# A change to a kernel

A Trainium2 kernel in raw Bass. Each change is traced through the code before it is run; then its result is given, and at the end why.

## The inputs

From the reference program:

~~~python
D_MODEL = 1024
BATCH = 1
SEQ = 512
DEPTH = 1
HEAD_DIM = 64
SWA_Q_HEADS = 8
SWA_KV_HEADS = 2
SWA_WINDOW = 128
FOX_HEADS = 8
BLOCK = 128
ROPE_THETA = 10000.0
N_EXPERTS = 32
TOP_K = 4
D_FF_EXPERT = D_MODEL
SWIGLU_LIMIT = 7.0
SWIGLU_ALPHA = 1.702
EPS = 1e-6
NEG = -1e30
ATTN_SCALE = HEAD_DIM ** -0.5
SWA_Q_W = SWA_Q_HEADS * HEAD_DIM
SWA_KV_W = SWA_KV_HEADS * HEAD_DIM
FOX_W = FOX_HEADS * HEAD_DIM
IN_SPLITS = (SWA_Q_W, SWA_KV_W, SWA_KV_W, FOX_W, FOX_W, FOX_W, FOX_HEADS, 2 * D_MODEL)
IN_W = SWA_Q_W + 2 * SWA_KV_W + 3 * FOX_W + FOX_HEADS + 2 * D_MODEL
kernel_name = "hybrid_swa_sink_fox_moe_block"
_drawn_inputs = setup_inputs
def setup_inputs(seed: int = 0) -> dict:
    key = jax.random.key(seed)
    ks = jax.random.split(key, 24)
    f32 = jnp.float32
    def nrm(k, shape, scale):
        return jax.random.normal(k, shape, f32) * scale
    L = DEPTH
    return {
        "x": nrm(ks[0], (BATCH, SEQ, D_MODEL), 1.0),
        "positions": (jnp.arange(SEQ, dtype=jnp.int32)[None, :]
                      + jax.random.randint(ks[1], (BATCH, 1), 0, 4096, dtype=jnp.int32)),
        "norm1_g": 1.0 + nrm(ks[2], (L, D_MODEL), 0.02),
        "w_in": nrm(ks[3], (L, D_MODEL, IN_W), D_MODEL ** -0.5),
        "b_forget": 3.0 + nrm(ks[4], (L, FOX_HEADS), 0.5),
        "b_gate": nrm(ks[5], (L, 2 * D_MODEL), 0.02),
        "q_norm_swa": 1.0 + nrm(ks[6], (L, HEAD_DIM), 0.02),
        "k_norm_swa": 1.0 + nrm(ks[7], (L, HEAD_DIM), 0.02),
        "sinks": nrm(ks[8], (L, SWA_Q_HEADS), 0.5),
        "q_norm_fox": 1.0 + nrm(ks[9], (L, HEAD_DIM), 0.02),
        "k_norm_fox": 1.0 + nrm(ks[10], (L, HEAD_DIM), 0.02),
        "w_o_swa": nrm(ks[11], (L, SWA_Q_W, D_MODEL), SWA_Q_W ** -0.5),
        "w_o_fox": nrm(ks[12], (L, FOX_W, D_MODEL), FOX_W ** -0.5),
        "w_out": nrm(ks[13], (L, D_MODEL, D_MODEL), D_MODEL ** -0.5),
        "norm2_g": 1.0 + nrm(ks[14], (L, D_MODEL), 0.02),
        "w_router": nrm(ks[15], (L, D_MODEL, N_EXPERTS), D_MODEL ** -0.5),
        "b_router": nrm(ks[16], (L, N_EXPERTS), 0.01),
        "w_gate_up": nrm(ks[17], (L, N_EXPERTS, D_MODEL, 2 * D_FF_EXPERT), D_MODEL ** -0.5),
        "b_gate_up": nrm(ks[18], (L, N_EXPERTS, 2 * D_FF_EXPERT), 0.01),
        "w_down": nrm(ks[19], (L, N_EXPERTS, D_FF_EXPERT, D_MODEL), D_FF_EXPERT ** -0.5),
        "b_down": nrm(ks[20], (L, N_EXPERTS, D_MODEL), 0.01),
    }
def setup_inputs(seed=0):
    import zlib
    import numpy as np
    out = dict(_drawn_inputs(seed))
    spreads = {}
    factors = {'b_gate': 4.408,
     'q_norm_swa': 3.457,
     'k_norm_swa': 3.969,
     'sinks': 31.057,
     'k_norm_fox': 3.563,
     'b_gate_up': 8.0,
     'b_down': 8.0}
    for name, (base, spread) in spreads.items():
        noise = np.random.default_rng([zlib.crc32(name.encode()), seed]).standard_normal(out[name].shape)
        drawn = base * np.exp(spread * noise) if base else spread * noise
        out[name] = __import__('jax').numpy.asarray(drawn.astype(out[name].dtype))
    for name, factor in factors.items():
        out[name] = (out[name] * factor).astype(out[name].dtype)
    return out
~~~

## The kernel

This version passes the check below. Parts that the changes do not touch are left out, as marked.

~~~python
from contextlib import ExitStack
import numpy as np
import concourse.bass as bass
from concourse import mybir
F32 = mybir.dt.float32
F32R = mybir.dt.float32r
BF16 = mybir.dt.bfloat16
I32 = mybir.dt.int32
ALU = mybir.AluOpType
ACT = mybir.ActivationFunctionType
AX = mybir.AxisListType
P = 128
HD = 64
ROPE_THETA = 10000.0
TOP_K = 4
LIMIT = 7.0
ALPHA = 1.702
EPS = 1e-6
NEG = -1e30
SCALE = HD ** -0.5
GW = 256
SLOTS = 96
MAGIC = 12582912.0
TWO_PI = 2.0 * np.pi
# ... lines 25 to 27 left out
def bc(ap, axis, n):
    new = ap.unsqueeze(axis)
    shape = list(new.shape)
    shape[axis] = n
    return new.broadcast_to(shape)
def hybrid_block(nc, x, positions, norm1_g, w_in, b_forget, b_gate, q_norm_swa, k_norm_swa, sinks,
                 q_norm_fox, k_norm_fox, w_o_swa, w_o_fox, w_out, norm2_g, w_router, b_router,
                 w_gate_up, b_gate_up, w_down, b_down, out):
    T, D = x.shape[1:]
    NB, KD = T // P, D // P
    HF = b_forget.shape[1]
    HQ = sinks.shape[1]
    QW, FW = HQ * HD, HF * HD
    KV = (w_in.shape[2] - QW - 3 * FW - HF - 2 * D) // (2 * HD)
    KVW = KV * HD
    QKV = QW + 2 * KVW + 3 * FW
    E, F = w_gate_up.shape[1], w_down.shape[2]
    F2 = 2 * F
    assert (NB, KD, HQ, HF, KV, E, F, QKV) == (4, 8, 8, 8, 2, 32, 1024, 2304)
    KA, VA, QF = QW, QW + KVW, QW + 2 * KVW
    KF, VF = QF + FW, QF + 2 * FW
    FL, GATE = QKV, QKV + HF
    SWA_H, FOX_H = HQ + KV, 2 * HF
    N_QKV, N_GATE, N_O, N_OUT = QKV // GW, 2 * D // GW, D // GW, D // GW
    G_GATE, G_O = N_QKV, N_QKV + N_GATE
    G_OUT = G_O + N_O
    G_END = G_OUT + N_OUT
    MAX_EXTRA = T * TOP_K // SLOTS
    LEVELS = -(-T // SLOTS) - 1
    ITEMS = E + MAX_EXTRA + 1
    N_AT, LAST_AT = 63, 62
# ... lines 59 to 63 left out
    with ExitStack() as ctx:
# ... lines 65 to 67 left out
            def __init__(self, size):
                self.start, self.end = Region.top, Region.top + size
                self.at = self.start
                Region.top = self.end
                assert self.end <= nc.sbuf_usable_end, (self.end, nc.sbuf_usable_end)
            def rewind(self, offset=0):
                self.at = self.start + offset
            def put(self, name, shape, dt=F32):
                size = int(np.prod(shape[1:])) * (2 if dt == BF16 else 4)
                t = nc.alloc_sbuf_tensor_at(name, shape, dt, offset=self.at)
                self.at += (size + 31) // 32 * 32
                assert self.at <= self.end, (name, self.at - self.end)
                return t
        K = 1024
# ... lines 82 to 96 left out
        gu_head = hold.put("gu_head", [P, 6, F2])
# ... lines 98 to 111 left out
        x_tok = xreg.put("x_tok", [P, NB, D])
# ... lines 113 to 137 left out
        aT = r2.put("aT", [P, KD, SLOTS])
        r2.at -= KD * SLOTS * 4
        aT_l = r2.put("aT_l", [P, KD, SLOTS], F32R)
# ... lines 141 to 167 left out
        aT_h = work.put("aT_h", [P, KD, SLOTS], F32R)
# ... lines 169 to 171 left out
        HN = SWA_H + FOX_H
# ... lines 173 to 197 left out
        bf_bc = const.put("bf_bc", [P, HF])
        sink_bc = const.put("sink_bc", [P, HQ])
        sink8 = const.put("sink8", [P, HQ])
        brt = const.put("brt", [P, E])
        w_rt = const.put("w_rt", [P, KD, E])
        g_sw = const.put("g_sw", [P, 2, HD])
        g_fx = const.put("g_fx", [P, 2])
        pos_i = const.put("pos_i", [P, NB], I32)
# ... lines 206 to 225 left out
        items = r2.put("items", [1, 64], I32)
# ... lines 227 to 235 left out
        ps = ctx.enter_context(nc.psum_tensor("ps", [P, 8, 512], F32))
# ... lines 237 to 239 left out
        h2_dram = nc.dram_tensor("h2_dram", (T, D), F32, kind="Internal").ap()
        acc_dram = nc.dram_tensor("acc_dram", (T + SLOTS, D), F32, kind="Internal").ap()
        BIG = 8.0 * T
# ... lines 243 to 248 left out
        w_dn_v = w_down.rearrange("l e (j k p) n -> (l e) j p k n", p=P, k=2)
        def sem(name):
            return ctx.enter_context(nc.semaphore(name))
        x_in = [sem(f"x_in{c}") for c in range(NB)]
        rows_in, small_in, wfl_in = sem("rows_in"), sem("small_in"), sem("wfl_in")
        stage_in = [sem("stage_in0"), sem("stage_in1")]
        b_dn_in = sem("b_dn_in")
        gu_in = [sem(f"gu_in{k}") for k in range(KD)]
        dn_in = [sem(f"dn_in{j}") for j in range(4)]
        pool_step, dve_step = sem("pool_step"), sem("dve_step")
        consts, ident_done, squared = sem("consts"), sem("ident_done"), sem("squared")
        var_ready, rstd_ready, hn_ready = sem("var_ready"), sem("rstd_ready"), sem("hn_ready")
        hT_ps, hT_hi, hT_ready = sem("hT_ps"), sem("hT_hi"), sem("hT_ready")
        rows_ps, vcol_ready, bgu_ready = sem("rows_ps"), sem("vcol_ready"), sem("bgu_ready")
        split_hi, split_lo = sem("split_hi"), sem("split_lo")
        group_done, group_out = sem("group_done"), sem("group_out")
# ... lines 265 to 283 left out
        bdn_ps, bdn_out, acc_set = sem("bdn_ps"), sem("bdn_out"), sem("acc_set")
        items_ready, zero_ready = sem("items_ready"), sem("zero_ready")
        sel_ready, list_ps, idx_ready, xg_in = sem("sel_ready"), sem("list_ps"), sem("idx_ready"), sem("xg_in")
        xT_ps, xT_ready = sem("xT_ps"), sem("xT_ready")
        gu_used = [sem(f"gu_used{k}") for k in range(KD)]
        g_biased, gu_out, g_ready, u_ready = sem("g_biased"), sem("gu_out"), sem("g_ready"), sem("u_ready")
        sig_ready, gs_ready, a_whole = sem("sig_ready"), sem("gs_ready"), sem("a_whole")
        a_hi, a_ready = sem("a_hi"), sem("a_ready")
# ... lines 292 to 295 left out
        dn_used = [sem(f"dn_used{j}") for j in range(4)]
        idx_s_ready, added, turn = sem("idx_s_ready"), sem("added"), sem("turn")
        y_ready, y_free = sem("y_ready"), sem("y_free")
        out_done = sem("out_done")
        def gu_chunk(k):
            return gu_head[:, k, :] if k < 6 else gu_tail[:, k - 6, :]
        def split_columns(chunk):
            return chunk.rearrange("p (a b n) -> p a b n", a=2, b=2)[:, :, 1, :]
        def gu_low(k):
            return split_columns(gu_head_l[:, k, :] if k < 6 else gu_tail_l[:, k - 6, :])
        units = [(c, b, h) for c in range(NB) for b in (0, 1) for h in range(8)]
        NU = len(units)
        QKT = [(s, j) for s in range(4) for j in range((HQ // 2, KV, HF // 2, HF // 2)[s])]
        QKT_BANK = (4, 5, 2, 3)
        def width(n):
            c, fox, _ = units[n]
            return (c + 1) * P if fox else min(c + 1, 2) * P
        block = ctx.enter_context(nc.Block())
        @block.sync
        def _(sp):
            for c in range(NB):
                sp.dma_start(x_tok[:, c, :], x_v[:, c, :]).then_inc(x_in[c], 16)
            for g in range(G_END):
                if g >= 2:
                    sp.wait_ge(split_lo, g - 1)
                dst, s = st_w[:, g % 2], stage_in[g % 2]
                if g < G_O:
                    c0 = g * GW if g < G_GATE else GATE + (g - G_GATE) * GW
                    sp.dma_start(dst, w_in_v[:, :, c0:c0 + GW]).then_inc(s, 16)
                elif g < G_OUT:
                    c0 = (g - G_O) * GW
                    sp.dma_start(dst[:, 0:4], w_oa_v[:, :, c0:c0 + GW]).then_inc(s, 16)
                    sp.dma_start(dst[:, 4:8], w_ob_v[:, :, c0:c0 + GW]).then_inc(s, 16)
                else:
                    c0 = (g - G_OUT) * GW
                    sp.dma_start(dst, w_out_v[:, :, c0:c0 + GW]).then_inc(s, 16)
                if g == 0:
                    sp.dma_start(wfl[:, :, 0:HF], w_in_v[:, :, FL:FL + HF]).then_inc(wfl_in, 16)
            def load_gu(e, k):
                src = w_gu_v[e, k] if isinstance(e, int) else w_gu_v[bass.ds(e, 1), k].rearrange("a p n -> (a p) n")
                sp.dma_start(gu_chunk(k), src).then_inc(gu_in[k], 16)
            def load_dn(e, j):
                src = w_dn_v[e, j] if isinstance(e, int) else w_dn_v[bass.ds(e, 1), j].rearrange("a p k n -> (a p) k n")
                sp.dma_start(wdn[:, j, :, :], src).then_inc(dn_in[j], 16)
            sp.wait_ge(m_sum, KD)
            for k in range(6):
                load_gu(0, k)
            sp.wait_ge(split_lo, G_END)
            for k in range(6, KD):
                load_gu(0, k)
            sp.wait_ge(group_done, G_END)
            for j in range(4):
                load_dn(0, j)
            for c in range(NB):
                sp.dma_start(b_dn[c * E:(c + 1) * E, :], b_down[0]).then_inc(b_dn_in, 16)
            for c in range(NB):
                sp.wait_ge(h2_ready, c + 1)
                sp.dma_start(h2_dram[c * P:(c + 1) * P, :], h2n[:, c, :]).then_inc(h2_stored, 16)
            for k in range(KD):
                sp.wait_ge(gu_used[k], 1)
                load_gu(1, k)
            sp.wait_ge(items_ready, 1)
            last = sp.value_load(items[0:1, LAST_AT:LAST_AT + 1], min_val=E - 1, max_val=E + MAX_EXTRA - 1)
            with sp.Fori(1, last) as i:
                e1 = sp.value_load(items[0:1, bass.ds(i + 1, 1)], min_val=0, max_val=E - 1)
                e = sp.value_load(items[0:1, bass.ds(i, 1)], min_val=0, max_val=E - 1)
                for k in range(KD):
                    sp.wait_ge(gu_used[k], i + 1)
                    load_gu(e1, k)
                for j in range(4):
                    sp.wait_ge(dn_used[j], i)
                    load_dn(e, j)
            e = sp.value_load(items[0:1, bass.ds(last, 1)], min_val=0, max_val=E - 1)
            for j in range(4):
                sp.wait_ge(dn_used[j], last)
                load_dn(e, j)
            sp.wait_ge(y_free, last + 2)
            sp.dma_start(out[0], acc_dram[0:T, :]).then_inc(out_done, 16)
            sp.wait_ge(out_done, 16)
        @block.gpsimd
        def _(pool):
            steps = [0]
            def then(ins):
                steps[0] += 1
                ins.then_inc(pool_step, 1)
                pool.wait_ge(pool_step, steps[0])
# ... lines 382 to 423 left out
            def gather():
                g.indirect_dma_start(out=xg[:, :], out_offset=None, in_=h2_dram[:, :],
                                     in_offset=bass.IndirectOffsetOnAxis(ap=idx_g[:, :], axis=0)).then_inc(xg_in, 16)
            def add_rows(n, column):
                pool.wait_ge(consts, 1)
                pool.wait_ge(y_ready, n + 1)
                g.tensor_copy(idx_s[:, :], idx_all[:, column]).then_inc(idx_s_ready, 1)
                pool.wait_ge(acc_set, 32)
                pool.wait_ge(idx_s_ready, n)
                g.indirect_dma_start(out=acc_dram[:, :],
                                     out_offset=bass.IndirectOffsetOnAxis(ap=idx_s[:, :], axis=0),
                                     in_=ysb[:, :], in_offset=None, compute_op=ALU.add).then_inc(added, 16)
                pool.wait_ge(added, n * 16)
                pool.sem_inc(y_free, 1)
# ... lines 438 to 454 left out
        def _(act):
            sc = nc.scalar
            act.dma_start(vec_rows[0:8, :], norm1_g[0].rearrange("(r c) -> r c", c=P)).then_inc(rows_in, 16)
            act.dma_start(vec_rows[8:16, :], norm2_g[0].rearrange("(r c) -> r c", c=P)).then_inc(rows_in, 16)
            act.dma_start(vec_rows[16:32, :], b_gate[0].rearrange("(r c) -> r c", c=P)).then_inc(rows_in, 16)
            act.dma_start(bgu_rows[:, :], b_gate_up[0]).then_inc(rows_in, 16)
            act.dma_start(bf_bc[:, :], b_forget[0].partition_broadcast(P)).then_inc(small_in, 16)
            act.dma_start(sink_bc[:, :], sinks[0].partition_broadcast(P)).then_inc(small_in, 16)
            act.dma_start(brt[:, :], b_router[0].partition_broadcast(P)).then_inc(small_in, 16)
            act.dma_start(g_sw[:, 0, :], q_norm_swa[0].partition_broadcast(P)).then_inc(small_in, 16)
            act.dma_start(g_sw[:, 1, :], k_norm_swa[0].partition_broadcast(P)).then_inc(small_in, 16)
            act.dma_start(w_rt[:, :, :], w_router[0].rearrange("(k p) e -> p k e", p=P)).then_inc(small_in, 16)
            with nc.allow_non_contiguous_dma(reason="a few hundred words onto partitions"):
                act.dma_start(pos_i[:, :], positions[0].rearrange("(c p) -> p c", p=P)).then_inc(small_in, 16)
                for a, w in enumerate((q_norm_fox, k_norm_fox)):
                    for half in (0, 1):
                        act.dma_start(g_fx[half * HD:(half + 1) * HD, a:a + 1],
                                      w[0].rearrange("(d o) -> d o", o=1)).then_inc(small_in, 16)
            for c in range(NB):
                act.wait_ge(x_in[c], 16)
                sc.activation(hn_tok[:, c, :], x_tok[:, c, :], ACT.Square,
                              accum_out=ssq[:, 0, c:c + 1]).then_inc(squared, 1)
            def split_high(g):
                act.wait_ge(stage_in[g % 2], stage_waits[g])
                if g >= 2:
                    act.wait_ge(group_done, g - 1)
                sc.copy(st_h[:, g % 2], st_w[:, g % 2]).then_inc(split_hi, 1)
# ... lines 482 to 552 left out
            def keep_odd(k):
                act.wait_ge(h2T_ps, k + 1)
                sc.activation(h2T[:, k, :], ps[:, 5, :], ACT.Identity,
                              scale=vcol[:, 8 + k:9 + k]).then_inc(h2T_out[1], 1)
# ... lines 557 to 575 left out
            def sigmoid(i, first=False):
                act.wait_ge(g_ready, i + 1)
                if not first:
                    act.wait_ge(gs_ready, i)
                sc.activation(act_s[:, :, :], act_g[:, :, :], ACT.Sigmoid, scale=ALPHA).then_inc(sig_ready, 1)
            def down_high(n, js=range(4)):
                for j in js:
                    act.wait_ge(consts, 1)
                    act.wait_ge(dn_in[j], n * 16)
                    sc.copy(wdn_h[:, j], wdn[:, j]).then_inc(dn_hi, 1)
            def act_high(i):
                act.wait_ge(a_whole, i + 1)
                sc.copy(aT_h[:, :, :], aT[:, :, :]).then_inc(a_hi, 1)
            def gate_up_high(n, ks):
                for k in ks:
                    act.wait_ge(consts, 1)
                    act.wait_ge(gu_in[k], n * 16 + 16)
                    if k < 4:
                        act.wait_ge(gu_used[k + 4], n)
                    else:
                        act.wait_ge(gu_used[k - 4], n + 1)
                    sc.copy(gu_hi[:, k % 4], split_columns(gu_chunk(k))).then_inc(gu_hi_done, 1)
            def rows_high(n):
                act.wait_ge(xT_ready, n + 1)
                sc.copy(xT_h[:, :, :], xT[:, :, :]).then_inc(xT_hi, 1)
            def keep_rows(i):
                act.wait_ge(rows_done, i)
                for half in (0, 1):
                    sc.copy(gu_tok[:, half, :], ps[0:SLOTS, 1 + 2 * half, :]).then_inc(rows_kept, 1)
            def weigh(n, column):
                act.wait_ge(consts, 1)
                act.wait_ge(dn_used[3], n)
                act.wait_ge(y_free, n)
                sc.activation(ysb[:, :].rearrange("p (b n) -> p b n", b=2), ps[0:SLOTS, 4:6, :], ACT.Identity,
                              scale=gate_all[:, column]).then_inc(y_ready, 1)
            act.wait_ge(bdn_out, 8)
            act.dma_start(acc_dram[0:T, :].rearrange("(c p) d -> p c d", p=P), x_tok[:, :, :]).then_inc(acc_set, 16)
            act.wait_ge(zero_ready, 1)
            act.dma_start(acc_dram[T:T + SLOTS, :], zero_rows[:, :]).then_inc(acc_set, 16)
# ... lines 615 to 622 left out
            def act_item(i, ahead=True):
                for j in range(4):
                    down_high(i, (j,))
                    gate_up_high(i, (4 + j,))
                keep_rows(i)
                if ahead:
                    rows_high(i + 1)
                    gate_up_high(i + 1, range(4))
                sigmoid(i)
                act_high(i)
                weigh(i, bass.ds(i - 1, 1))
            last = act.value_load(items[0:1, LAST_AT:LAST_AT + 1], min_val=E - 1, max_val=E + MAX_EXTRA - 1)
            with act.Fori(1, last) as i:
                act_item(i)
            act_item(last, ahead=False)
            n_items = act.value_load(items[0:1, N_AT:N_AT + 1], min_val=E, max_val=E + MAX_EXTRA)
            down_high(n_items)
            weigh(n_items, bass.ds(n_items - 1, 1))
        @block.vector
        def _(dve):
            v = nc.vector
            steps = [0]
            def then(ins):
                steps[0] += 1
                ins.then_inc(dve_step, 1)
                dve.wait_ge(dve_step, steps[0])
            def split_low(g):
                dve.wait_ge(split_hi, g + 1)
                v.tensor_tensor(st_l[:, g % 2], st_w[:, g % 2], st_h[:, g % 2].bitcast(F32),
                                ALU.subtract).then_inc(split_lo, 1)
            dve.wait_ge(squared, NB)
            v.tensor_scalar(ssq[:, 0, :], ssq[:, 0, :], 1.0 / D, EPS, ALU.mult, ALU.add).then_inc(var_ready, 1)
# ... lines 655 to 657 left out
            for c in range(NB):
                v.tensor_scalar(hn_tok[:, c, :], x_tok[:, c, :], rstd[:, 0, c:c + 1], None, ALU.mult).then_inc(hn_ready, 1)
            split_low(0)
            dve.wait_ge(vcol_ready, 1)
            for k in range(KD):
                dve.wait_ge(hT_hi, k + 1)
                v.scalar_tensor_tensor(out=hT_l[:, k, :], in0=ps[:, k % 4, :], scalar=vcol[:, k:k + 1],
                                       in1=hT_h[:, k, :].bitcast(F32), op0=ALU.mult,
                                       op1=ALU.subtract).then_inc(hT_ready, 1)
            split_low(1)
            dve.wait_ge(wfl_hi, 1)
            v.tensor_tensor(wfl_hl[:, :, 32:64], wfl[:, :, :], wfl_hl[:, :, 0:32].bitcast(F32),
                            ALU.subtract).then_inc(wfl_ready, 1)
            dve.wait_ge(rows_ps, 2)
            v.tensor_copy(bgu[:, :, :].rearrange("p e j -> p j e"),
                          ps[:, 7, :].rearrange("p (j e) -> p j e", e=E)).then_inc(bgu_ready, 1)
            dve.wait_ge(consts, 1)
            dve.wait_ge(small_in, 16 * 11)
            then(v.tensor_copy(pos_f[:, :], pos_i[:, :]))
            then(v.tensor_tensor(ang[:, :, :], bc(pos_f[:, :], 2, HD // 2), bc(inv[:, :], 1, NB), ALU.mult))
# ... lines 678 to 752 left out
            def finish_block(u):
                c, b = u // 2, u % 2
                dve.wait_ge(probs, 8 * u + 8)
                sums = den[:, 8 * u:8 * u + 8]
                if b == 0:
                    dve.wait_ge(snk_exp, c + 1)
                    then(v.tensor_tensor(sums, sums, snk[:, :], ALU.add))
                then(v.reciprocal(rden[:, 8 * u:8 * u + 8], sums))
                dve.wait_ge(pv_done, 8 * u + 8)
                v.tensor_tensor(o_tok[:, c, b * QW:(b + 1) * QW].rearrange("p (h d) -> p h d", d=HD),
                                ps[:, 6 + b, :].rearrange("p (h d) -> p h d", d=HD),
                                bc(rden[:, 8 * u:8 * u + 8], 2, HD), ALU.mult).then_inc(o_out, 1)
# ... lines 765 to 790 left out
            def merge_low(j):
                dve.wait_ge(m_hi, j + 1)
                v.tensor_tensor(mT_l[:, j, :], merge_s[:, j % 2, :], mT_h[:, j, :].bitcast(F32),
                                ALU.subtract).then_inc(m_ready, 1)
# ... lines 795 to 814 left out
            def keep_even(k):
                dve.wait_ge(h2T_ps, k + 1)
                v.tensor_scalar(h2T[:, k, :], ps[:, 4, :], vcol[:, 8 + k:9 + k], None, ALU.mult).then_inc(h2T_out[0], 1)
# ... lines 818 to 869 left out
            def pick(i, first=False):
                if not first:
                    dve.wait_ge(list_ps, i)
                for c in range(NB):
                    ins = v.tensor_scalar(sel[:, c, :], iota_f[:, 0:SLOTS],
                                          slot_tab[:, c, i:i + 1] if isinstance(i, int) else slot_tab[:, c, bass.ds(i, 1)],
                                          None, ALU.is_equal)
                ins.then_inc(sel_ready, 1)
            def index(i, first=False):
                col = slice(i, i + 1) if isinstance(i, int) else bass.ds(i, 1)
                dve.wait_ge(list_ps, i + 1)
                if not first:
                    dve.wait_ge(xg_in, i * 16)
                v.tensor_scalar(idx_g[:, :], list_v[:, 0:1], BIG, float(T - 1), ALU.add, ALU.min)
                v.tensor_scalar(idx_all[:, col], list_v[:, 0:1], BIG, spare[0:SLOTS, :], ALU.add, ALU.min)
                v.tensor_copy(gate_all[:, col], list_v[:, 1:2]).then_inc(idx_ready, 1)
            def move_rows(i, first=False):
                dve.wait_ge(xT_ps, i + 1)
                if not first:
                    dve.wait_ge(gu_used[KD - 1], i)
                v.tensor_tensor(xT[:, :, :], xT_ps_v, bc(vcol[:, 8:8 + KD], 2, SLOTS), ALU.mult).then_inc(xT_ready, 1)
            def rows_low(n):
                dve.wait_ge(xT_hi, n)
                v.tensor_tensor(xT_l[:, :, :], xT[:, :, :], xT_h[:, :, :].bitcast(F32), ALU.subtract).then_inc(xT_split, 1)
            def gate_up_low(n, ks):
                for k in ks:
                    dve.wait_ge(gu_hi_done, n * KD + (k + 1))
                    v.tensor_tensor(gu_low(k), split_columns(gu_chunk(k)), gu_hi[:, k % 4].bitcast(F32),
                                    ALU.subtract).then_inc(gu_split, 1)
            def activate(i, e, first=False, ahead=True):
                at = bgu[:, e, :] if isinstance(e, int) else bgu[:, bass.ds(e, 1), :].rearrange("p a j -> p (a j)")
                if not first:
                    dve.wait_ge(a_ready, i)
                if first:
                    dve.wait_ge(gu_used[KD - 1], 1)
                else:
                    dve.wait_ge(gu_turned, i)
# ... lines 907 to 917 left out
                dve.wait_ge(gs_ready, i + 1)
                dve.wait_ge(u_ready, i + 1)
                if not first:
                    dve.wait_ge(dn_used[3], i)
                v.scalar_tensor_tensor(out=aT[:, :, :], in0=act_u[:, :, :], scalar=1.0, in1=act_g[:, :, :],
                                       op0=ALU.add, op1=ALU.mult).then_inc(a_whole, 1)
                dve.wait_ge(a_hi, i + 1)
                v.tensor_tensor(aT_l[:, :, :], aT[:, :, :], aT_h[:, :, :].bitcast(F32),
                                ALU.subtract).then_inc(a_ready, 1)
            def down_low(n, js=range(4)):
                for j in js:
                    dve.wait_ge(dn_hi, n * 4 + (j + 1))
                    v.tensor_tensor(wdn_l[:, j], wdn[:, j], wdn_h[:, j].bitcast(F32),
                                    ALU.subtract).then_inc(dn_lo, 1)
            pick(0, first=True)
            index(0, first=True)
            then(v.tensor_scalar(ext[:, :], cnt[:, :], float(SLOTS), None, ALU.is_gt))
            for j in range(2, LEVELS + 1):
                then(v.scalar_tensor_tensor(out=ext[:, :], in0=cnt[:, :], scalar=float(SLOTS * j), in1=ext[:, :],
                                            op0=ALU.is_gt, op1=ALU.add))
            then(v.tensor_tensor_scan(ext_in[:, :], ext[:, :], zeros[:, 0:E], 0.0, ALU.add, ALU.add))
            v.tensor_tensor(ext_ex[:, :], ext_in[:, :], ext[:, :], ALU.subtract)
            number = iota_f[:, 0:MAX_EXTRA]
# ... lines 941 to 948 left out
            then(v.tensor_scalar(items_f[:, N_AT:N_AT + 1], ext_in[0:1, E - 1:E], float(E), None, ALU.add))
            v.tensor_copy(items[:, :], items_f[:, :]).then_inc(items_ready, 1)
            move_rows(0, first=True)
            pick(1)
# ... lines 953 to 957 left out
            for c in range(NB):
                then(v.tensor_tensor(onehot_t[:, :, :], onehot[:, :, :], bc(r_gt[:, c, :], 1, MAX_EXTRA), ALU.mult))
                then(v.tensor_reduce(row_tab[:, c, E:E + MAX_EXTRA, 1], onehot_t[:, :, :], AX.X, ALU.add))
                then(v.tensor_tensor(onehot_t[:, :, :], onehot[:, :, :], bc(slot_tab[:, c, 0:E], 1, MAX_EXTRA), ALU.mult))
                then(v.tensor_reduce(slot_tab[:, c, E:E + MAX_EXTRA], onehot_t[:, :, :], AX.X, ALU.add))
                then(v.tensor_tensor(slot_tab[:, c, E:E + MAX_EXTRA], slot_tab[:, c, E:E + MAX_EXTRA], item_b[:, :],
                                     ALU.subtract))
                for m in (2 * c, 2 * c + 1):
                    n0 = m % 2 * 512
                    dve.wait_ge(bdn_ps, m + 1)
                    v.tensor_tensor(x_tok[:, c, n0:n0 + 512], x_tok[:, c, n0:n0 + 512], ps[:, 4 + m % 2, :],
                                    ALU.add).then_inc(bdn_out, 1)
            dve.sem_inc(gu_split, KD)
            dve.sem_inc(dn_lo, 4)
            move_rows(1)
            activate(0, 0, first=True)
            dve.wait_ge(bdn_out, 8)
            v.memset(need[:, 0:1], 0.0).then_inc(y_ready, 1)
            def dve_item(i, ahead=True):
                e = dve.value_load(items[0:1, bass.ds(i, 1)], min_val=0, max_val=E - 1)
                pick(i + 1)
                for j in range(4):
                    down_low(i, (j,))
                    gate_up_low(i, (4 + j,))
                    if j == 1:
                        index(i + 1)
                move_rows(i + 1)
                activate(i, e, ahead=ahead)
            last = dve.value_load(items[0:1, LAST_AT:LAST_AT + 1], min_val=E - 1, max_val=E + MAX_EXTRA - 1)
            with dve.Fori(1, last) as i:
                dve_item(i)
            dve_item(last, ahead=False)
            n_items = dve.value_load(items[0:1, N_AT:N_AT + 1], min_val=E, max_val=E + MAX_EXTRA)
            down_low(n_items)
        @block.tensor
        def _(pe):
            pe.wait_ge(ident_done, 1)
            pe.wait_ge(rows_in, 64)
            pe.transpose(ps[:, 6, 0:32], vec_rows[:, :], ident[0:32, 0:32]).then_inc(rows_ps, 1)
            for j in range(2 * KD):
# ... lines 998 to 1007 left out
            def rows_times_group(dst, xh, xl, wh, wl, waits):
                n = xh.shape[1]
                for k in range(n):
                    if waits:
                        pe.wait_ge(m_ready, k + 1)
                    pe.matmul(dst, xh[:, k], wh[:, k], start=(k == 0), stop=False)
                    pe.matmul(dst, xh[:, k], wl[:, k], start=False, stop=False)
                    ins = pe.matmul(dst, xl[:, k], wh[:, k], start=False, stop=(k == n - 1))
                return ins
            def group_times_rows(dst, wh, wl, xh, xl):
                n = wh.shape[1]
                for k in range(n):
                    pe.matmul(dst, wh[:, k], xh[:, k], start=(k == 0), stop=False)
                    pe.matmul(dst, wh[:, k], xl[:, k], start=False, stop=False)
                    ins = pe.matmul(dst, wl[:, k], xh[:, k], start=False, stop=(k == n - 1))
                return ins
            def token_group(bank, buffer, xh, xl, waits=False):
                for c in range(NB):
                    dst = ps[:, bank + c // 2, c % 2 * GW:(c % 2 + 1) * GW]
                    s = slice(c * P, (c + 1) * P)
                    ins = rows_times_group(dst, xh[:, :, s], xl[:, :, s], st_h[:, buffer], st_l[:, buffer],
                                           waits and c == 0)
                ins.then_inc(group_done, 1)
            pe.wait_ge(hT_ready, KD)
# ... lines 1032 to 1053 left out
            def gate_group(b):
                for d in (0, 1):
                    s = slice(d * P, (d + 1) * P)
                    ins = group_times_rows(ps[:, 2 * b + d, :], st_h[:, b, :, s], st_l[:, b, :, s], hT_h, hT_l)
                ins.then_inc(group_done, 1)
# ... lines 1059 to 1096 left out
            def unit_transposes(n):
                pe.wait_ge(probs, n + 1)
                if n >= 2:
                    pe.wait_ge(pT_ready, n - 1)
                for kb in range(width(n) // P):
                    ins = pe.transpose(ps[:, 4 + n % 2, kb * P:(kb + 1) * P], p_sb[:, n % 3, kb * P:(kb + 1) * P], ident[:, :])
                ins.then_inc(pT_ps, 1)
            def unit_values(n):
                c, fox, h = units[n]
                u, nk = n // 8, width(n) // P
                pe.wait_ge(pT_ready, n + 1)
                if n % 8 == 0 and u >= 2:
                    pe.wait_ge(o_out, u - 1)
                v0 = VF + h * HD if fox else VA + h // (HQ // KV) * HD
                for kb in range(nk):
                    ins = pe.matmul(ps[:, 6 + fox, h * HD:(h + 1) * HD], pT_sb[:, n % 2, kb * P:(kb + 1) * P],
                                    tok[:, c + 1 - nk + kb, v0:v0 + HD], start=(kb == 0), stop=(kb == nk - 1))
                ins.then_inc(pv_done, 1)
# ... lines 1115 to 1144 left out
            def turn_x1(m):
                pe.wait_ge(x1_ready, m + 1)
                for k in (2 * m, 2 * m + 1):
                    if k >= 2:
                        pe.wait_ge(h2T_out[k % 2], k // 2)
                    for c in range(NB):
                        ins = pe.transpose(ps[:, 4 + k % 2, c * P:(c + 1) * P], x_tok[:, c, k * P:(k + 1) * P], ident[:, :])
                    ins.then_inc(h2T_ps, 1)
            def route(m):
                for k in (2 * m, 2 * m + 1):
                    pe.wait_ge(h2T_out[k % 2], k // 2 + 1)
                    for c in range(NB):
                        ins_logits[0] = pe.matmul(ps[:, 6, c * E:(c + 1) * E], h2T[:, k, c * P:(c + 1) * P], w_rt[:, k, :],
                                                  start=(k == 0 and c == 0), stop=(k == KD - 1), skip_group_check=True)
# ... lines 1159 to 1182 left out
            def lists(i, first=False):
                pe.wait_ge(sel_ready, i + 1)
                if not first:
                    pe.wait_ge(idx_ready, i)
                for c in range(NB):
                    rhs = row_tab[:, c, i, :] if isinstance(i, int) else \
                        row_tab[:, c, bass.ds(i, 1), :].rearrange("p a t -> p (a t)")
                    ins = pe.matmul(list_v, sel[:, c, :], rhs, start=(c == 0), stop=(c == NB - 1))
                ins.then_inc(list_ps, 1)
            def turn_rows(i, first=False):
                pe.wait_ge(xg_in, i * 16 + 16)
                if not first:
                    pe.wait_ge(xT_ready, i)
                for k in range(KD):
                    ins = pe.transpose(xT_ps_v[:, k], xg[:, k * P:(k + 1) * P], ident[0:SLOTS, 0:SLOTS])
                ins.then_inc(xT_ps, 1)
            def bias_rows(c):
                pe.wait_ge(gateT_ready, 1)
                pe.wait_ge(b_dn_in, 16 * NB)
                for m in (2 * c, 2 * c + 1):
                    if m >= 2:
                        pe.wait_ge(bdn_out, m - 1)
                    pe.matmul(ps[:, 4 + m % 2, :], gateT[c * E:(c + 1) * E, :],
                              b_dn[c * E:(c + 1) * E, m % 2 * 512:(m % 2 + 1) * 512], start=True, stop=True).then_inc(bdn_ps, 1)
            def gate_up(i, first=False):
                if first:
                    pe.wait_ge(xT_ready, 1)
                else:
                    pe.wait_ge(xT_split, i)
                    pe.wait_ge(gu_out, i)
                for k in range(KD):
                    if first:
                        pe.wait_ge(gu_in[k], 16)
                    else:
                        pe.wait_ge(gu_split, i * KD + (k + 1))
                        for half in (0, 1):
                            dst, w_h, w_l = ps[0:SLOTS, 1 + 2 * half, :], gu_hi[:, k % 4, half, :], gu_low(k)[:, half, :]
                            pe.matmul(dst, xT_h[:, k, :], w_h, start=(k == 0), stop=False)
                            pe.matmul(dst, xT_h[:, k, :], w_l, start=False, stop=False)
                            ins = pe.matmul(dst, xT_l[:, k, :], w_h, start=False, stop=(k == KD - 1))
                        if k == KD - 1:
                            ins.then_inc(rows_done, 1)
                    for f in range(2 * KD) if first else (*range(0, 4), *range(8, 12)):
                        ins = pe.matmul(gu_v[:, f], gu_chunk(k)[:, f * P:(f + 1) * P], xT[:, k, :],
                                        start=(k == 0 and f % 4 == 0), stop=(k == KD - 1), skip_group_check=True)
                    ins.then_inc(gu_used[k], 1)
                    if k == 1:
                        lists(i + 1)
                    if first and 2 <= k < 2 + NB:
                        bias_rows(k - 2)
            def turn_gate_up(i):
                for half in (0, 1):
                    pe.wait_ge(rows_kept, i * 2)
                    for j in range(4):
                        ins = pe.transpose(gu_v[:, 8 * half + 4 + j], gu_tok[:, half, j * P:(j + 1) * P],
                                           ident[0:SLOTS, 0:SLOTS])
                ins.then_inc(gu_turned, 1)
            def down(n):
                pe.wait_ge(a_ready, n)
                pe.wait_ge(y_ready, n)
                for j in range(4):
                    pe.wait_ge(dn_lo, n * 4 + (j + 1))
                    for k in (0, 1):
                        f = 2 * j + k
                        a_h, a_l = aT_h[:, f, :], aT_l[:, f, :]
                        for half in (0, 1):
                            s = slice(half * 512, (half + 1) * 512)
                            w_h, w_l = wdn_h[:, j, k, s], wdn_l[:, j, k, s]
                            pe.matmul(ps[0:SLOTS, 4 + half, :], a_h, w_h, start=(f == 0), stop=False)
                            pe.matmul(ps[0:SLOTS, 4 + half, :], a_h, w_l, start=False, stop=False)
                            ins = pe.matmul(ps[0:SLOTS, 4 + half, :], a_l, w_h, start=False, stop=(f == KD - 1))
                    ins.then_inc(dn_used[j], 1)
            lists(0, first=True)
            turn_rows(0, first=True)
            gate_up(0, first=True)
            turn_rows(1)
            pe.wait_ge(items_ready, 1)
            n_items = pe.value_load(items[0:1, N_AT:N_AT + 1], min_val=E, max_val=E + MAX_EXTRA)
            with pe.Fori(1, n_items) as i:
                gate_up(i)
                turn_rows(i + 1)
                turn_gate_up(i)
                down(i)
            down(n_items)
_INS = ["x", "positions", "norm1_g", "w_in", "b_forget", "b_gate", "q_norm_swa", "k_norm_swa", "sinks",
        "q_norm_fox", "k_norm_fox", "w_o_swa", "w_o_fox", "w_out", "norm2_g", "w_router", "b_router",
        "w_gate_up", "b_gate_up", "w_down", "b_down"]
def kernel(**inputs):
    import numpy as _np
    import concourse.bacc as _bacc
# ... lines 1273 to 1275 left out
    for name in _INS:
        a = _np.ascontiguousarray(inputs[name])
        arrays[f"in_{name}_dram"] = a
        args.append(nc.dram_tensor(f"in_{name}_dram", a.shape, mybir.dt.from_np(a.dtype), kind="ExternalInput").ap())
    args.append(nc.dram_tensor("out_0_dram", inputs["x"].shape, F32, kind="ExternalOutput").ap())
# ... lines 1281 to 1284 left out
~~~

## The check

Each version is built for the chip and then run in the instruction-level simulator with its race detector on. The run must end, and the outputs must be finite and agree with the reference within bounds. A version can fail by a data race, a semaphore race, a deadlock, NaN or inf, wrong values, a read of memory that it has not written, or a refusal by the build. The simulator fills memory that was never written with NaN and refuses most reads of bytes that still belong to an earlier tile. The race detector takes semaphore waits and drains, with what follows from them, as order. Queue order serves between TensorE's matmuls and transposes, except in the row-tile case below; on another engine it does not order a compute instruction's write after an earlier compute instruction's read, whatever the distance. It also counts as data races, when nothing orders them, two engines on one PSUM bank and 32-partition quadrant, reads included; two matmuls from different row tiles of one tiling mode into one bank and quadrant; and two Pool instructions in which different Q7 cores both read or both write the same 16 partitions, the cores being counted from each operand's start partition. A wait on an engine's compute instruction covers its earlier compute instructions. Most reads of SBUF or PSUM bytes last written under another tensor's name are refused, padding included.

## Change 1, to the kernel above

~~~diff
--- before.py
+++ after.py
@@ -255,6 +255,7 @@
         b_dn_in = sem("b_dn_in")
         gu_in = [sem(f"gu_in{k}") for k in range(KD)]
         dn_in = [sem(f"dn_in{j}") for j in range(4)]
+        last_dn_in = [sem(f"last_dn_in{j}") for j in range(4)]
         pool_step, dve_step = sem("pool_step"), sem("dve_step")
         consts, ident_done, squared = sem("consts"), sem("ident_done"), sem("squared")
         var_ready, rstd_ready, hn_ready = sem("var_ready"), sem("rstd_ready"), sem("hn_ready")
@@ -331,6 +332,19 @@
                     sp.dma_start(dst, w_out_v[:, :, c0:c0 + GW]).then_inc(s, 16)
                 if g == 0:
                     sp.dma_start(wfl[:, :, 0:HF], w_in_v[:, :, FL:FL + HF]).then_inc(wfl_in, 16)
+                if g == 1:
+                    sp.dma_start(bf_bc[:, :], b_forget[0].partition_broadcast(P)).then_inc(small_in, 16)
+                    sp.dma_start(sink_bc[:, :], sinks[0].partition_broadcast(P)).then_inc(small_in, 16)
+                    sp.dma_start(brt[:, :], b_router[0].partition_broadcast(P)).then_inc(small_in, 16)
+                    sp.dma_start(g_sw[:, 0, :], q_norm_swa[0].partition_broadcast(P)).then_inc(small_in, 16)
+                    sp.dma_start(g_sw[:, 1, :], k_norm_swa[0].partition_broadcast(P)).then_inc(small_in, 16)
+                    sp.dma_start(w_rt[:, :, :], w_router[0].rearrange("(k p) e -> p k e", p=P)).then_inc(small_in, 16)
+                    with nc.allow_non_contiguous_dma(reason="a few hundred words onto partitions"):
+                        sp.dma_start(pos_i[:, :], positions[0].rearrange("(c p) -> p c", p=P)).then_inc(small_in, 16)
+                        for a, w in enumerate((q_norm_fox, k_norm_fox)):
+                            for half in (0, 1):
+                                sp.dma_start(g_fx[half * HD:(half + 1) * HD, a:a + 1],
+                                             w[0].rearrange("(d o) -> d o", o=1)).then_inc(small_in, 16)
             def load_gu(e, k):
                 src = w_gu_v[e, k] if isinstance(e, int) else w_gu_v[bass.ds(e, 1), k].rearrange("a p n -> (a p) n")
                 sp.dma_start(gu_chunk(k), src).then_inc(gu_in[k], 16)
@@ -344,13 +358,16 @@
             for k in range(6, KD):
                 load_gu(0, k)
             sp.wait_ge(group_done, G_END)
-            for j in range(4):
+            for j in (0, 1):
                 load_dn(0, j)
             for c in range(NB):
                 sp.dma_start(b_dn[c * E:(c + 1) * E, :], b_down[0]).then_inc(b_dn_in, 16)
             for c in range(NB):
                 sp.wait_ge(h2_ready, c + 1)
                 sp.dma_start(h2_dram[c * P:(c + 1) * P, :], h2n[:, c, :]).then_inc(h2_stored, 16)
+            for j in (2, 3):
+                sp.wait_ge(xg_in, 16)
+                load_dn(0, j)
             for k in range(KD):
                 sp.wait_ge(gu_used[k], 1)
                 load_gu(1, k)
@@ -367,8 +384,9 @@
                     load_dn(e, j)
             e = sp.value_load(items[0:1, bass.ds(last, 1)], min_val=0, max_val=E - 1)
             for j in range(4):
-                sp.wait_ge(dn_used[j], last)
-                load_dn(e, j)
+                sp.wait_ge(gu_used[j], last + 1)
+                sp.dma_start(gu_head[:, j, :].rearrange("p (k n) -> p k n", k=2),
+                             w_dn_v[bass.ds(e, 1), j].rearrange("a p k n -> (a p) k n")).then_inc(last_dn_in[j], 16)
             sp.wait_ge(y_free, last + 2)
             sp.dma_start(out[0], acc_dram[0:T, :]).then_inc(out_done, 16)
             sp.wait_ge(out_done, 16)
@@ -458,18 +476,6 @@
             act.dma_start(vec_rows[8:16, :], norm2_g[0].rearrange("(r c) -> r c", c=P)).then_inc(rows_in, 16)
             act.dma_start(vec_rows[16:32, :], b_gate[0].rearrange("(r c) -> r c", c=P)).then_inc(rows_in, 16)
             act.dma_start(bgu_rows[:, :], b_gate_up[0]).then_inc(rows_in, 16)
-            act.dma_start(bf_bc[:, :], b_forget[0].partition_broadcast(P)).then_inc(small_in, 16)
-            act.dma_start(sink_bc[:, :], sinks[0].partition_broadcast(P)).then_inc(small_in, 16)
-            act.dma_start(brt[:, :], b_router[0].partition_broadcast(P)).then_inc(small_in, 16)
-            act.dma_start(g_sw[:, 0, :], q_norm_swa[0].partition_broadcast(P)).then_inc(small_in, 16)
-            act.dma_start(g_sw[:, 1, :], k_norm_swa[0].partition_broadcast(P)).then_inc(small_in, 16)
-            act.dma_start(w_rt[:, :, :], w_router[0].rearrange("(k p) e -> p k e", p=P)).then_inc(small_in, 16)
-            with nc.allow_non_contiguous_dma(reason="a few hundred words onto partitions"):
-                act.dma_start(pos_i[:, :], positions[0].rearrange("(c p) -> p c", p=P)).then_inc(small_in, 16)
-                for a, w in enumerate((q_norm_fox, k_norm_fox)):
-                    for half in (0, 1):
-                        act.dma_start(g_fx[half * HD:(half + 1) * HD, a:a + 1],
-                                      w[0].rearrange("(d o) -> d o", o=1)).then_inc(small_in, 16)
             for c in range(NB):
                 act.wait_ge(x_in[c], 16)
                 sc.activation(hn_tok[:, c, :], x_tok[:, c, :], ACT.Square,
@@ -629,14 +635,14 @@
                     rows_high(i + 1)
                     gate_up_high(i + 1, range(4))
                 sigmoid(i)
-                act_high(i)
+                if ahead:
+                    act_high(i)
                 weigh(i, bass.ds(i - 1, 1))
             last = act.value_load(items[0:1, LAST_AT:LAST_AT + 1], min_val=E - 1, max_val=E + MAX_EXTRA - 1)
             with act.Fori(1, last) as i:
                 act_item(i)
             act_item(last, ahead=False)
             n_items = act.value_load(items[0:1, N_AT:N_AT + 1], min_val=E, max_val=E + MAX_EXTRA)
-            down_high(n_items)
             weigh(n_items, bass.ds(n_items - 1, 1))
         @block.vector
         def _(dve):
@@ -921,16 +927,24 @@
                     dve.wait_ge(dn_used[3], i)
                 v.scalar_tensor_tensor(out=aT[:, :, :], in0=act_u[:, :, :], scalar=1.0, in1=act_g[:, :, :],
                                        op0=ALU.add, op1=ALU.mult).then_inc(a_whole, 1)
-                dve.wait_ge(a_hi, i + 1)
-                v.tensor_tensor(aT_l[:, :, :], aT[:, :, :], aT_h[:, :, :].bitcast(F32),
-                                ALU.subtract).then_inc(a_ready, 1)
+                if ahead:
+                    dve.wait_ge(a_hi, i + 1)
+                    v.tensor_tensor(aT_l[:, :, :], aT[:, :, :], aT_h[:, :, :].bitcast(F32),
+                                    ALU.subtract).then_inc(a_ready, 1)
             def down_low(n, js=range(4)):
                 for j in js:
                     dve.wait_ge(dn_hi, n * 4 + (j + 1))
                     v.tensor_tensor(wdn_l[:, j], wdn[:, j], wdn_h[:, j].bitcast(F32),
                                     ALU.subtract).then_inc(dn_lo, 1)
+            def add_bias(c):
+                for m in (2 * c, 2 * c + 1):
+                    n0 = m % 2 * 512
+                    dve.wait_ge(bdn_ps, m + 1)
+                    v.tensor_tensor(x_tok[:, c, n0:n0 + 512], x_tok[:, c, n0:n0 + 512], ps[:, 4 + m % 2, :],
+                                    ALU.add).then_inc(bdn_out, 1)
             pick(0, first=True)
             index(0, first=True)
+            add_bias(0)
             then(v.tensor_scalar(ext[:, :], cnt[:, :], float(SLOTS), None, ALU.is_gt))
             for j in range(2, LEVELS + 1):
                 then(v.scalar_tensor_tensor(out=ext[:, :], in0=cnt[:, :], scalar=float(SLOTS * j), in1=ext[:, :],
@@ -962,11 +976,8 @@
                 then(v.tensor_reduce(slot_tab[:, c, E:E + MAX_EXTRA], onehot_t[:, :, :], AX.X, ALU.add))
                 then(v.tensor_tensor(slot_tab[:, c, E:E + MAX_EXTRA], slot_tab[:, c, E:E + MAX_EXTRA], item_b[:, :],
                                      ALU.subtract))
-                for m in (2 * c, 2 * c + 1):
-                    n0 = m % 2 * 512
-                    dve.wait_ge(bdn_ps, m + 1)
-                    v.tensor_tensor(x_tok[:, c, n0:n0 + 512], x_tok[:, c, n0:n0 + 512], ps[:, 4 + m % 2, :],
-                                    ALU.add).then_inc(bdn_out, 1)
+                if c + 1 < NB:
+                    add_bias(c + 1)
             dve.sem_inc(gu_split, KD)
             dve.sem_inc(dn_lo, 4)
             move_rows(1)
@@ -987,8 +998,6 @@
             with dve.Fori(1, last) as i:
                 dve_item(i)
             dve_item(last, ahead=False)
-            n_items = dve.value_load(items[0:1, N_AT:N_AT + 1], min_val=E, max_val=E + MAX_EXTRA)
-            down_low(n_items)
         @block.tensor
         def _(pe):
             pe.wait_ge(ident_done, 1)
@@ -1228,8 +1237,8 @@
                     ins.then_inc(gu_used[k], 1)
                     if k == 1:
                         lists(i + 1)
-                    if first and 2 <= k < 2 + NB:
-                        bias_rows(k - 2)
+                    if first and 2 <= k < 1 + NB:
+                        bias_rows(k - 1)
             def turn_gate_up(i):
                 for half in (0, 1):
                     pe.wait_ge(rows_kept, i * 2)
@@ -1237,6 +1246,15 @@
                         ins = pe.transpose(gu_v[:, 8 * half + 4 + j], gu_tok[:, half, j * P:(j + 1) * P],
                                            ident[0:SLOTS, 0:SLOTS])
                 ins.then_inc(gu_turned, 1)
+            def last_down(n):
+                pe.wait_ge(a_whole, n)
+                pe.wait_ge(y_ready, n)
+                for f in range(KD):
+                    pe.wait_ge(last_dn_in[f // 2], 16)
+                    for half in (0, 1):
+                        w = gu_head[:, f // 2, f % 2 * D + half * 512:f % 2 * D + (half + 1) * 512]
+                        ins = pe.matmul(ps[0:SLOTS, 4 + half, :], aT[:, f, :], w, start=(f == 0), stop=(f == KD - 1))
+                ins.then_inc(dn_used[3], 1)
             def down(n):
                 pe.wait_ge(a_ready, n)
                 pe.wait_ge(y_ready, n)
@@ -1253,6 +1271,7 @@
                             ins = pe.matmul(ps[0:SLOTS, 4 + half, :], a_l, w_h, start=False, stop=(f == KD - 1))
                     ins.then_inc(dn_used[j], 1)
             lists(0, first=True)
+            bias_rows(0)
             turn_rows(0, first=True)
             gate_up(0, first=True)
             turn_rows(1)
@@ -1263,7 +1282,7 @@
                 turn_rows(i + 1)
                 turn_gate_up(i)
                 down(i)
-            down(n_items)
+            last_down(n_items)
 _INS = ["x", "positions", "norm1_g", "w_in", "b_forget", "b_gate", "q_norm_swa", "k_norm_swa", "sinks",
         "q_norm_fox", "k_norm_fox", "w_o_swa", "w_o_fox", "w_out", "norm2_g", "w_router", "b_router",
         "w_gate_up", "b_gate_up", "w_down", "b_down"]
~~~

### Trace

1. The hunks, in order.
   - Semaphores `last_dn_in0..3` are new.
   - Eleven small DMAs (`bf_bc`, `sink_bc`, `brt`, `g_sw`, `w_rt`, `pos_i`, `g_fx`) move from the ACT queue to the SP queue at `g == 1`.
   - `load_dn(0, j)` for j = 2, 3 moves behind the h2 stores and `sp.wait_ge(xg_in, 16)`.
   - SP puts the last item's down weights into `gu_head[:, 0:4]`, after `gu_used[j] >= last + 1`.
   - ACT skips `act_high` for the last item and drops `down_high(n_items)`.
   - DVE skips the `aT_l` split for the last item and drops `down_low(n_items)`.
   - `add_bias(0)` runs right after `index(0)`; blocks 1 to 3 run in the table loop.
   - PE runs `bias_rows(0)` after `lists(0)`, and `bias_rows(k - 1)` at k = 2, 3, 4.
   - `last_down` replaces `down(n_items)`: plain F32 matmuls from `aT` and `gu_head`, into banks 4 and 5.

2. Small loads. The new block holds 7 + 2*2 = 11 DMAs of 16 each, total 176. DVE's `dve.wait_ge(small_in, 16 * 11)` needs exactly 176, so the order of completion does not matter. SP reaches g = 1 with no wait (`if g >= 2`), so no cycle arises. All were HWDGE-capable copies on ACT and remain so on SP. `stage_in` is a separate semaphore, so the `stage_waits` counts do not change.

3. Down weights for item 0. Does anything before `gather()` of item 0 need `dn_in[2]`? `down_high(n)` waits `dn_in[j] >= n*16` and first runs in `act_item(1)`. The first gather needs h2 stored, and SP issues those stores before the new wait. The index for it comes from `index(0, first=True)`, which needs `lists(0)`. Nothing there uses `wdn`. The wait of 16 can be met only by gather 0: gather 1 would raise the count from 16 to 32, and `index(1)` waits `xg_in >= 16` before it gives the next index. This closes.

4. Bias order on PE and DVE. PE: `lists(0)`, then `bias_rows(0)`, which waits `gateT_ready` and `b_dn_in >= 64`. SP issues the four `b_dn` loads before any `h2_ready` wait, so they arrive. m = 0 and 1 write banks 4 and 5 with no `bdn_out` wait. The previous printed readers of those banks are `keep_even` and `keep_odd`; `route` made PE wait `h2T_out[k % 2] >= k // 2 + 1`, that is 4 on each at k = 6 and 7. Both readers have finished. The producer of `gateT` is in lines left out, and PE waits for it.

5. DVE: `add_bias(0)` waits `bdn_ps >= 1`, then 2, giving `bdn_out` 1 and 2. It now precedes `move_rows(0)`. PE's `bias_rows(0)` needs neither `items_ready` nor `xT_ready`, so it does not wait on later DVE work. Then `gate_up(0)` waits `xT_ready >= 1`, given by `move_rows(0)` before the table loop. At k = 1, `lists(1)` wants `sel_ready >= 2`, from `pick(1)`, also before the loop. At k = 2, m = 2 waits `bdn_out >= 1` and m = 3 waits 2: both met. `add_bias(1)` in trip c = 0 takes `bdn_ps` 3 and 4. At k = 4, m = 7 waits `bdn_out >= 6`, supplied by `add_bias(2)` in trip c = 1. `add_bias(3)` comes in trip c = 2 and c = 3 adds none. The total is 8, which ACT's `bdn_out >= 8` wants.

6. Does the early write of `x_tok[:, 0]` race with older reads? PE's transposes of `x_tok` precede the matmul that raises `bdn_ps`, and the wait covers them. DVE's own earlier accesses precede `pick(0)`, whose `sel_ready` PE waited for before `list_ps`; `index(0)` waited on that. If another engine produces `h2n` from `x_tok`, its read was formerly ordered through `h2_ready`, `h2_stored`, `xg_in`, `xT_ps`, and `move_rows(0)`; that chain no longer stands before block 0's write. The producer of `h2n` is in lines left out, so this stays a residual risk.

7. Last weights. n_items = last + 1. PE's `Fori(1, n_items)` runs i = 1..last, so chunk j's `gu_used[j]` ends at 1 + last. SP's wait of last + 1 is met only after `gate_up(last)` finished chunk j. With last = 31 the wait is 32: one from the first call and 31 from the loop. ACT's and DVE's reads of the chunk and the `gu_low` writes precede `gu_split`, which PE waited for. `ahead=False` stops any `gate_up_high(last + 1)`. In `act_item(last)`, only chunks 4 to 7 are still split, and the new DMA writes 0 to 3.

8. Bytes and names. Each `gu_head[:, j]` has F2 = 2048 words, and the DMA writes k = 0, 1 of 1024 each. `last_down` reads `f % 2 * D + half * 512`, at offsets 0, 512, 1024 and 1536, each 512 wide: all written, and under the name `gu_head`. f = 2j + k agrees with `w_dn_v`. `last_dn_in[f // 2] >= 16` comes from one DMA, and the Trainium skill (DMA: Bandwidth & Descriptors) says the full 16 means that all data has landed.

9. `aT` and `aT_l` share an address. For item last, DVE writes all of `aT` after `dn_used[3] >= last`, so `down(last)` has finished its reads of `aT_l` and `aT_h`. `aT_l` is not written afterwards because of `if ahead:`, so `aT` keeps its values and name. `a_whole` reaches last + 1 = n_items, as `last_down` waits. `a_ready` stops at last, which is all that `down(last)` and `activate(last)` want. The lines of `activate` left out are not guessed at.

10. Down pipeline counts. `dn_in[j]` receives item 0 plus loop items 1..last-1, hence last*16; `down_high(last)` wants last*16. `dn_hi` and `dn_lo` need nothing more. `last_down` raises only `dn_used[3]` to n_items, which `weigh(n_items)` wants; no one wants a higher count from the other three. `y_ready` is 1 from the memset plus last weighs, so the wait for n_items holds after `weigh(last)` has read banks 4 and 5. `y_free` is unchanged, so SP's last + 2 still closes.

11. Legality. Both operands are F32 with 128 contraction partitions, 96 output rows and 512 columns, within a 2 KiB bank. The Trainium skill (PSUM — Partial Sum Buffer) allows 512 fp32 per bank; each half starts its own bank at f = 0. Full fp32 replaces the split product, with no loss. No SBUF is added. Four semaphores are added; the total is not fully printed.

12. The riskiest printed access is the last down DMA into `gu_head`, closed by `sp.wait_ge(gu_used[j], last + 1)`, with the `aT` alias closed by `if ahead:`. The only open point is an unseen reader of `x_tok` beside the earlier bias add. No fault follows from printed lines, so the forecast is that the version will pass.

Verdict before the run: it passes the check (chance of passing: 82 in 100).

### Result

The version passed the check.

## Why change 1 passed

A near version failed with a semaphore race:

~~~text
SemaphoreRace: SP (I-431) increments semaphore 118:dn_in0 from 496 to 512 and is not ordered after Activation (I-1209)'s wait for it >= 496, which can be met by SP (I-390) (incremented it to 496) and also by this update: on hardware the wait may pass after either.
~~~

From that version to this one:

~~~diff
--- before.py
+++ after.py
@@ -256,4 +256,5 @@
         gu_in = [sem(f"gu_in{k}") for k in range(KD)]
         dn_in = [sem(f"dn_in{j}") for j in range(4)]
+        last_dn_in = [sem(f"last_dn_in{j}") for j in range(4)]
         pool_step, dve_step = sem("pool_step"), sem("dve_step")
         consts, ident_done, squared = sem("consts"), sem("ident_done"), sem("squared")
@@ -343,6 +344,6 @@
                         for a, w in enumerate((q_norm_fox, k_norm_fox)):
                             for half in (0, 1):
-                                        sp.dma_start(g_fx[half * HD:(half + 1) * HD, a:a + 1],
-                                                              w[0].rearrange("(d o) -> d o", o=1)).then_inc(small_in, 16)
+                                sp.dma_start(g_fx[half * HD:(half + 1) * HD, a:a + 1],
+                                             w[0].rearrange("(d o) -> d o", o=1)).then_inc(small_in, 16)
             def load_gu(e, k):
                 src = w_gu_v[e, k] if isinstance(e, int) else w_gu_v[bass.ds(e, 1), k].rearrange("a p n -> (a p) n")
@@ -386,5 +387,5 @@
                 sp.wait_ge(gu_used[j], last + 1)
                 sp.dma_start(gu_head[:, j, :].rearrange("p (k n) -> p k n", k=2),
-                             w_dn_v[bass.ds(e, 1), j].rearrange("a p k n -> (a p) k n")).then_inc(dn_in[j], 16)
+                             w_dn_v[bass.ds(e, 1), j].rearrange("a p k n -> (a p) k n")).then_inc(last_dn_in[j], 16)
             sp.wait_ge(y_free, last + 2)
             sp.dma_start(out[0], acc_dram[0:T, :]).then_inc(out_done, 16)
@@ -1250,5 +1251,5 @@
                 pe.wait_ge(y_ready, n)
                 for f in range(KD):
-                    pe.wait_ge(dn_in[f // 2], n * 16)
+                    pe.wait_ge(last_dn_in[f // 2], 16)
                     for half in (0, 1):
                         w = gu_head[:, f // 2, f % 2 * D + half * 512:f % 2 * D + (half + 1) * 512]
~~~

The easiest break is the completion count of the last down weights. `load_dn` for item 30 of the loop brings `dn_in0` to 496, and ACT's `down_high(last)` waits for `n * 16`. With 496 = 31 * 16, `last` is 31. The new DMA waits only for `gu_used[j]` at `last + 1`, 32. PE can reach that in `gate_up(31)`, whose chunk-0 split ACT did in `act_item(30)`, before ACT's wait on `dn_in0`. Nothing there needs the 496 load to have landed either.

In the near version that DMA also raised `dn_in[j]`, to 512: the message's SP (I-431) against Activation (I-1209). Two DMAs in flight then share one semaphore, so early completions of the later can fill the wait for the earlier, and `wdn` may be read too soon. The rule comes from the message, and the Trainium skill (DMA: Bandwidth & Descriptors) states the same: one semaphore per in-flight slot.

`.then_inc(last_dn_in[j], 16)` with `pe.wait_ge(last_dn_in[f // 2], 16)` removes it. Each has one incrementer. The kernel before change 1 was protected by `sp.wait_ge(dn_used[j], last)`, which follows `dn_lo`, `dn_hi` and so ACT's wait.

The trace in hindsight. Steps 7, 8 and 10 decided it: 7 has chunk j free at `gu_used[j]` 32, 8 has `last_dn_in[f // 2]` raised by one DMA, and 10 has `dn_in[j]` ending at `last*16`, 496, exactly what `down_high(last)` wants. The trace did not say that a shared `dn_in` would race, though its numbers show it. Step 3's order also holds: gather 1 follows `index(1)`'s wait for gather 0, so only gather 0 meets SP's wait of 16. Steps 4 and 6 rested on left-out lines, the producers of `gateT` and `h2n`. The pass settles step 6's doubt about an unseen `x_tok` reader for the checker, not for the chip.

To carry over. When a change issues a DMA earlier, under a weaker wait, into a new buffer, check whether its completion semaphore can still have both an earlier DMA in flight and a waiter for the earlier DMA's count, without the new one, not yet past; if so, as here, it needs a semaphore of its own or a wait that puts it behind that waiter or behind the earlier DMA's completion.
